# A change to a kernel

A Trainium2 kernel in raw Bass. Each change is traced through the code before it is run; then its result is given, and at the end why.

## The inputs

From the reference program:

~~~python
D_MODEL = 1024
BATCH = 1
SEQ = 256
DEPTH = 2
CONV_WIDTH = D_MODEL // 2
CONV_GROUPS = 8
CONV_K = 3
HEAD_DIM = 64
ATT_WIDTH = D_MODEL - CONV_WIDTH
ATT_HEADS = ATT_WIDTH // HEAD_DIM
IN_WIDTH = 3 * CONV_WIDTH + 3 * ATT_WIDTH
MOBA_BLOCK = 256
MOBA_TOPK = 3
QUERY_CHUNK = 32
ROPE_THETA = 10000.0
N_GROUPS = 4
EXPERTS_PER_GROUP = 4
N_EXPERTS = N_GROUPS * EXPERTS_PER_GROUP
TOP_K_IN_GROUP = 2
D_FF_EXPERT = D_MODEL // 4
EPS = 1e-6
NEG = -1e30
kernel_name = "hymba_conv_moba_hmoe_adaln"
_drawn_inputs = setup_inputs
def setup_inputs(seed: int = 0) -> dict:
    key = jax.random.key(seed)
    ks = jax.random.split(key, 24)
    f32 = jnp.float32
    D, L = D_MODEL, DEPTH
    def nrm(k, shape, s):
        return jax.random.normal(k, shape, f32) * s
    x = jax.random.normal(ks[0], (BATCH, SEQ, D), f32)
    c = jax.random.normal(ks[1], (BATCH, D), f32)
    offset = jax.random.randint(ks[2], (BATCH, 1), 0, 4096, dtype=jnp.int32)
    positions = offset + jnp.arange(SEQ, dtype=jnp.int32)[None, :]
    return {
        "x": x,
        "c": c,
        "positions": positions,
        "norm1_g": 1.0 + nrm(ks[3], (L, D), 0.02),
        "norm2_g": 1.0 + nrm(ks[4], (L, D), 0.02),
        "w_ada": nrm(ks[5], (L, D, 6 * D), 0.5 * D ** -0.5),
        "b_ada": nrm(ks[6], (L, 6 * D), 0.02),
        "w_in": nrm(ks[7], (L, D, IN_WIDTH), D ** -0.5),
        "conv_w": nrm(ks[8], (L, CONV_K, CONV_WIDTH), CONV_K ** -0.5),
        "q_norm_g": 1.0 + nrm(ks[9], (L, HEAD_DIM), 0.02),
        "k_norm_g": 1.0 + nrm(ks[10], (L, HEAD_DIM), 0.02),
        "conv_out_g": 1.0 + nrm(ks[11], (L, CONV_WIDTH), 0.02),
        "attn_out_g": 1.0 + nrm(ks[12], (L, ATT_WIDTH), 0.02),
        "w_out": nrm(ks[13], (L, D, D), D ** -0.5),
        "w_router_group": nrm(ks[14], (L, D, N_GROUPS), D ** -0.5),
        "b_router_group": nrm(ks[15], (L, N_GROUPS), 0.01),
        "w_router_expert": nrm(ks[16], (L, D, N_EXPERTS), D ** -0.5),
        "b_router_expert": nrm(ks[17], (L, N_EXPERTS), 0.01),
        "w_gate": nrm(ks[18], (L, N_EXPERTS, D, D_FF_EXPERT), D ** -0.5),
        "w_up": nrm(ks[19], (L, N_EXPERTS, D, D_FF_EXPERT), D ** -0.5),
        "w_down": nrm(ks[20], (L, N_EXPERTS, D_FF_EXPERT, D), D_FF_EXPERT ** -0.5),
    }
def setup_inputs(seed=0):
    import zlib
    import numpy as np
    out = dict(_drawn_inputs(seed))
    spreads = {}
    factors = {'norm1_g': 4.453,
     'norm2_g': 4.272,
     'q_norm_g': 8.0,
     'k_norm_g': 8.0,
     'conv_out_g': 6.026,
     'attn_out_g': 6.671,
     'b_router_group': 6.695,
     'b_router_expert': 8.0}
    for name, (base, spread) in spreads.items():
        noise = np.random.default_rng([zlib.crc32(name.encode()), seed]).standard_normal(out[name].shape)
        drawn = base * np.exp(spread * noise) if base else spread * noise
        out[name] = __import__('jax').numpy.asarray(drawn.astype(out[name].dtype))
    for name, factor in factors.items():
        out[name] = (out[name] * factor).astype(out[name].dtype)
    return out
~~~

## The kernel

This version passes the check below. Parts that the changes do not touch are left out, as marked.

~~~python
from contextlib import ExitStack
import concourse.bass as bass
import numpy as np
from concourse import mybir
ALU = mybir.AluOpType
ACT = mybir.ActivationFunctionType
AX = mybir.AxisListType
F32 = mybir.dt.float32
F32R = mybir.dt.float32r
I32 = mybir.dt.int32
P = 128
EPS = 1e-6
# ... lines 13 to 16 left out
TWO_PI_B = 0.00193500518798828125
TWO_PI_C = 2 * np.pi - TWO_PI_A - TWO_PI_B
PI_IN = 3.1415925
# ... lines 20 to 25 stand in the diff
def trunk(nc, x, c, positions, norm1_g, norm2_g, w_ada, b_ada, w_in, conv_w, q_norm_g, k_norm_g,
          conv_out_g, attn_out_g, w_out, w_rg, b_rg, w_re, b_re, w_gate, w_up, w_down, out):
    _, S, D = x.shape
    L = norm1_g.shape[0]
    CW = conv_out_g.shape[1]
    AW = attn_out_g.shape[1]
    HD = q_norm_g.shape[1]
    H = AW // HD
    NE, _, F = w_gate.shape[1:]
# ... lines 35 to 37 left out
    T = S // P
    KD = D // P
    KC = CW // P
    HH = HD // 2
    SCALE = float(HD) ** -0.5
    assert (S, D, CW, AW, HD, F, NG, EG) == (256, 1024, 512, 512, 64, 256, 4, 4)
# ... lines 44 to 49 left out
    wout_v = w_out.rearrange("l (s k p) n -> l s p k n", s=2, k=KC)
    ada_v = w_ada.rearrange("l (p k) n -> l p k n", k=KD)
# ... lines 52 to 55 left out
    with ExitStack() as ctx:
        def sb(name, shape, dt=F32):
            return ctx.enter_context(nc.sbuf_tensor(name, shape, dt))
        def sem(name):
            return ctx.enter_context(nc.semaphore(name))
        ps = ctx.enter_context(nc.psum_tensor("ps", [P, 8, 512], F32))
        raw = sb("raw", [P, RAW, 2048])
# ... lines 63 to 67 left out
        act_hi = sb("act_hi", [P, KD, S], F32R)
        act_lo = sb("act_lo", [P, KD, S], F32R)
        tokmaj = sb("tokmaj", [P, T, D])
        qkT = sb("qkT", [P, 2, H // 2, S])
        v_sb = sb("v_sb", [P, T, AW])
        cbc = sb("cbc", [P, 2, KC, S])
        cb, cc = cbc[:, 0, :, :], cbc[:, 1, :, :]
# ... lines 75 to 81 left out
        ones = sb("ones", [P, P])
# ... lines 83 to 86 left out
        c_rep = sb("c_rep", [P, KD, 32])
# ... lines 88 to 102 left out
        before = sb("before", [P, P])
# ... lines 104 to 124 left out
        hg = (qkT[:, :, :, :].rearrange("p w c s -> p (w c) s"),
# ... lines 126 to 134 left out
        r_land = qkT[:, :, :, :].rearrange("p w c s -> p (w c s)")
        rg_in = r_land[:, 0:64].rearrange("p (l h n) -> p l h n", l=L, h=2)
        re_in = r_land[:, 64:320].rearrange("p (l h n) -> p l h n", l=L, h=2)
        stage = qkT[:, :, :, :].rearrange("p w c s -> p (w c s)")
# ... lines 139 to 149 left out
        raw_full = [sem(f"raw_full{r}") for r in range(RAW)]
# ... lines 151 to 157 left out
        lo_done = sem("lo_done")
        unit_used = sem("unit_used")
        const_ready = sem("const_ready")
# ... lines 161 to 166 stand in the diff
        mod_ready = sem("mod_ready")
        sq_done = sem("sq_done")
        rstd_sum = sem("rstd_sum")
# ... lines 170 to 190 left out
        pT_done = sem("pT_done")
        pT_ready = sem("pT_ready")
        pv_done = sem("pv_done")
# ... lines 194 to 199 stand in the diff
        yatt_sum = sem("yatt_sum")
        yatt_root = sem("yatt_root")
        yatt_ready = sem("yatt_ready")
# ... lines 203 to 250 left out
        chunks = [("A0", 0), ("A1", 0)]
        for l in range(L):
            chunks += [("G", l), ("M", l), ("A", l + 1)] if l + 1 < L else [("G1", l), ("M", l), ("G2", l)]
        chunk_of = {q: i for i, q in enumerate(chunks)}
# ... lines 255 to 261 stand in the diff
            return (n + 1) % RING
        stream = [("a", 0, k) for k in range(4)] + [("w", 0, 0), ("w", 0, 1)]
        stream += [("a", 1, 0), ("a", 1, 1), ("w", 0, 2), ("a", 1, 2), ("a", 1, 3)]
        for l in range(L):
            stream += [("w", l, u) for u in range(3 if l == 0 else 2, 11)]
            g, late = chunk_of[("G" if l + 1 < L else "G1", l)], chunk_of[("A", l + 1) if l + 1 < L else ("G2", l)]
            stream += [("a", g, k) for k in range(chunk_units[g])]
            stream += [("w", l, u) for u in range(11, 16)]
            stream += [("a", chunk_of[("M", l)], k) for k in range(KD)]
            stream += [("a", late, k) for k in range(chunk_units[late])]
# ... lines 272 to 282 left out
        ring_slot, landed = {}, {}
        counts, pos = [0] * RAW, 0
        for unit in stream:
            if unit[0] == "x":
                continue
            r = pos % RAW
            counts[r] += 32 if unit[0] == "g" or unit[0] == "a" and unit[1] < 2 else 16
            ring_slot[unit], landed[unit] = r, counts[r]
# ... lines 291 to 295 left out
        def _(sp):
            def load(unit):
                kind, l, i = unit
                r = ring_slot[unit]
                dst = raw[:, r, :]
                if kind == "a":
                    which, layer = chunks[l]
                    row = ada_v[layer, :, i, :]
                    if which in ("A0", "A1"):
                        c0 = 512 * int(which == "A1")
                        for j in range(2):
                            sp.dma_start(dst.rearrange("p (j v n) -> p j v n", j=2, v=2)[:, j, :, :],
                                         ada_v[layer, :, 2 * i + j, 0:2 * D].rearrange("p (v n) -> p v n", v=2)
                                         [:, :, c0:c0 + 512]).then_inc(raw_full[r], 16)
# ... lines 310 to 314 left out
                    elif which == "G":
# ... lines 316 to 319 left out
                    sp.dma_start(dst, src).then_inc(raw_full[r], 16)
                elif kind == "w" and i < 12:
                    blk, half = in_unit(i)
                    step = 2 if unit == ("w", 0, 0) else 4
                    for k0 in range(0, 4, step):
                        sp.dma_start(dst.rearrange("p (k n) -> p k n", k=4)[:, k0:k0 + step, :],
                                     win_v[l, :, 4 * half + k0:4 * half + k0 + step, blk * 512:(blk + 1) * 512]
                                     ).then_inc(w_rest if k0 else raw_full[r], 16)
                elif kind == "w":
                    s, half = (i - 12) // 2, i % 2
                    sp.dma_start(dst.rearrange("p (k n) -> p k n", k=2),
                                 wout_v[l, s, :, 2 * half:2 * half + 2, :]).then_inc(raw_full[r], 16)
                elif kind == "g":
                    e, h = i
                    parts = dst.rearrange("p (g k f) -> p g k f", g=2, k=4)
                    for g, w in enumerate((gate_v, up_v)):
                        sp.dma_start(parts[:, g, :, :], w[l, e, h]).then_inc(raw_full[r], 16)
                else:
                    sp.dma_start(dst.rearrange("p (k n) -> p k n", k=2), down_v[l, i]
# ... lines 339 to 345 stand in the diff
                elif kind == "g":
                    sp.wait_ge(gu_used, 2 * (NP * l + i[0] // 2) + i[1] + 1)
                else:
                    sp.wait_ge(down_used, 2 * (NP * l + i // 2 + 1))
            def extra_loads(l):
                sp.wait_ge(over_known, l + 1)
                with sp.If(sp.value_load(over_i[0:1, l:l + 1], min_val=0, max_val=1) > 0):
                    sp.wait_ge(gu_used, 2 * NP * (l + 1))
                    for e in range(NE):
                        for part in range(3):
                            sp.wait_ge(x_used, 3 * NE * l + 3 * e + part)
                            if part < 2:
                                dst = stage.rearrange("p (g k f) -> p g k f", g=2, k=4)
                                for g, w in enumerate((gate_v, up_v)):
                                    sp.dma_start(dst[:, g, :, :], w[l, e, part]).then_inc(x_full, 16)
                            else:
                                sp.dma_start(stage.rearrange("p (k n) -> p k n", k=2), down_v[l, e]
                                             ).then_inc(x_full, 16)
                with sp.Else():
                    sp.sem_inc(x_full, X_LOADS)
            sp.dma_start(c_col[:, :], c.rearrange("a (p k) -> (a p) k", k=KD)).then_inc(c_landed, 16)
            holder = [None] * RAW
            for unit in stream:
                if unit[0] == "x":
                    extra_loads(unit[1])
                    continue
                r = ring_slot[unit]
                if holder[r] is not None:
                    wait_free(holder[r])
                holder[r] = unit
                load(unit)
            for t in range(T):
                sp.wait_ge(res_ready, T * (L - 1) + t + 1)
                sp.dma_start(out_v[:, t, :], res[:, t, :]).then_inc(out_done, 16)
            sp.wait_ge(out_done, 16 * T)
        @block.gpsimd
        def _(pool):
# ... lines 383 to 389 left out
            pool.memset(ones[:, :], 1.0)
# ... lines 391 to 410 left out
            pool.wait_ge(ada_used, units_before[1])
# ... lines 412 to 426 left out
            for l in range(L - 1):
                pool.wait_ge(mod_sum, steps_before[chunk_of[("G", l)]])
# ... lines 429 to 440 left out
            for g, kind in enumerate(("G1", "G2")):
                pool.wait_ge(mod_sum, steps_before[chunk_of[(kind, L - 1)]])
# ... lines 443 to 453 left out
        def _(act):
# ... lines 455 to 468 left out
            def split_half(l, i):
                n = HALVES * l + i
                unit = ("w", l, i // 2)
                r = ring_slot[unit]
                act.wait_ge(raw_full[r], landed[unit])
                if n == 1:
                    act.wait_ge(w_rest, 16)
                if n >= RING:
                    act.wait_ge(unit_used, n - RING + 1)
                if l > 0 and i < RING and slot(n) < 3:
                    act.wait_ge(scatter_done, (NP + 1) * l)
                elif l > 0 and i == 2:
                    act.wait_ge(scatter_done, (NP + 1) * l - 2)
                act.activation(whi[:, slot(n), :], raw[:, r, (i % 2) * 1024:(i % 2 + 1) * 1024], ACT.Copy
                               ).then_inc(hi_done, 1)
            def split(l, u):
                split_half(l, 2 * u)
                split_half(l, 2 * u + 1)
            def ada_out(kind, l):
                q = chunk_of[(kind, l)]
                act.wait_ge(ada_used, units_before[q + 1])
                if q > 0:
                    act.wait_ge(mod_sum, steps_before[q])
                if kind == "M":
                    act.wait_ge(gate_full, 16 * (l + 1))
                act.activation(mod_rows[:, :], ps[:, 6, :], ACT.Copy).then_inc(mod_evac, 1)
# ... lines 495 to 537 left out
            for l in range(L):
# ... lines 539 to 572 left out
                split(l, 5)
                qk_out(0)
                split(l, 6)
                qk_out(1)
                split(l, 7)
# ... lines 578 to 581 left out
                act.activation(cb, ps[:, 2:4, :].rearrange("p a (b s) -> p (a b) s", s=S),
                               ACT.Copy).then_inc(proj_evac, 1)
                split(l, 8)
                split(l, 9)
                act.wait_ge(unit_used, n0 + 16)
                act.activation(cc, ps[:, 4:6, :].rearrange("p a (b s) -> p (a b) s", s=S),
                               ACT.Copy).then_inc(proj_evac, 1)
                split(l, 10)
                act.wait_ge(rw_ready, 1)
                for w in range(2):
                    act.wait_ge(qkT_done, 2 * l + w + 1)
                    bank = (0, 2)[w]
                    act.activation(qkT[:, w, :, :],
                                   ps[:, bank:bank + 2, :].rearrange("p a (b s) -> p (a b) s", s=S),
# ... lines 596 to 598 left out
                split(l, 11)
                split_half(l, 24)
                pT_out(0)
                pT_out(1)
                split_half(l, 25)
                exps(2)
                exps(3)
                split(l, 13)
                pT_out(2)
                pT_out(3)
                split_half(l, 28)
                act.wait_ge(yconv_ready, l + 1)
                act.activation(cb, cc, ACT.Square).then_inc(csq_ready, 1)
                act.wait_ge(unit_used, n0 + 24)
                act.activation(v_sb[:, :, :], ps[:, 4:6, :], ACT.Copy).then_inc(proj_evac, 1)
                act.wait_ge(csum_done, l + 1)
                act.activation(cb[:, 0, :], ps[:, 7, S:2 * S], ACT.Sqrt, scale=1.0 / CW,
                               bias=eps_col).then_inc(croot, 1)
                split_half(l, 29)
# ... lines 618 to 624 stand in the diff
                    ins = act.activation(hf[:, KC + j, :], ps[:, 4 + j // 2, (j % 2) * S:(j % 2 + 1) * S],
# ... lines 626 to 631 stand in the diff
                               ).then_inc(rstd_sum, 1)
                root(m, 0)
                act.wait_ge(row_added, 4 * l + 3)
# ... lines 635 to 648 left out
                for pair, bank in ((1, 5), (3, 1)):
                    act.wait_ge(xT_done, 4 * m + pair + 1)
                    for j in (2 * pair, 2 * pair + 1):
                        ins = act.activation(hf[:, j, :], ps[:, bank, (j % 2) * S:(j % 2 + 1) * S],
# ... lines 653 to 659 left out
                act.activation(logit4, ps[:, 4, 0:S], ACT.Copy).then_inc(rows_ready, 1)
                if l + 1 < L:
                    ada_out("A", l + 1)
                def piece_out(q, g):
                    act.wait_ge(gather_done, 4 * (NQ * l + q) + g + 1)
                    bank = g if q == 0 else 1
                    for j in range(2):
                        k = 2 * g + j
                        ins = act.activation(hg[q % 2][:, k, :], ps[:, bank, j * S:(j + 1) * S], ACT.Identity,
# ... lines 669 to 732 left out
        def _(dve):
# ... lines 734 to 743 left out
            def split_half(l, i):
                n = HALVES * l + i
                dve.wait_ge(hi_done, n + 1)
                dve.tensor_tensor(wlo[:, slot(n), :],
                                  raw[:, ring_slot[("w", l, i // 2)], (i % 2) * 1024:(i % 2 + 1) * 1024],
                                  whi[:, slot(n), :].bitcast(F32), ALU.subtract).then_inc(lo_done, 1)
            def split(l, u):
                split_half(l, 2 * u)
                split_half(l, 2 * u + 1)
# ... lines 753 to 756 left out
            def token_scale(m, t):
# ... lines 758 to 763 left out
                dve.tensor_scalar(dst, src, stat[:, t:t + 1], None, ALU.mult).then_inc(xn_ready[t], 1)
# ... lines 765 to 795 left out
            dve.tensor_tensor(r_sum[:, :], ident[:, 0:NR], ident[:, 32:32 + NR], ALU.add).then_inc(rsum_ready, 1)
# ... lines 797 to 807 left out
            def first_modulation(a):
                dve.wait_ge(mod_sum, a + 1)
                ks = slice(4 * a, 4 * a + 4)
                dve.tensor_tensor(mod_t[:, 0, :, ks], ps[:, 7, 0:8].rearrange("p (j v) -> p v j", v=2),
                                  mod_col[:, 0, ks, 0:2].rearrange("p j v -> p v j"), ALU.add).then_inc(mod_read, 1)
                dve.wait_ge(mod_read, a + 1)
# ... lines 814 to 816 left out
            def modulation(kind, l):
                h = 0 if kind == "A" else 1
                step = steps_before[chunk_of[(kind, l)]]
                dve.wait_ge(mod_sum, step + 1)
                dve.tensor_tensor(mod_t[:, h, :, :].rearrange("p v (a j) -> p v a j", a=2),
                                  ps[:, 7, 0:16].rearrange("p (j v a) -> p v a j", j=4, v=2),
                                  mod_col[:, h, :, 6 * l + 3 * h:6 * l + 3 * h + 2]
                                  .rearrange("p (a j) v -> p v a j", a=2), ALU.add).then_inc(mod_read, 1)
                dve.wait_ge(mod_read, step + 1)
                dve.scalar_tensor_tensor(out=mod_t[:, h, 1, :], in0=mod_t[:, h, 1, :], scalar=1.0,
                                         in1=mod_col[:, h, :, (6 + h) * L + l], op0=ALU.add, op1=ALU.mult
                                         ).then_inc(mod_ready, 1)
            def gate_row(kind, l):
                q = chunk_of[(kind, l)]
                width = 512 if kind == "G" else 256
                dve.wait_ge(ada_used, units_before[q + 1])
                dve.wait_ge(gate_bias, 32 * (L - 1) + 16 * (gates_before[q] - L + 2) if kind != "G" else 32 * (l + 1))
# ... lines 834 to 852 left out
            for l in range(L):
# ... lines 854 to 874 left out
                def head_squares(w):
# ... lines 876 to 880 left out
                    dve.tensor_reduce(stat[:, 4:36].rearrange("p (t w h) -> p w t h", t=T, w=2)[:, w, :, :],
                                      squares.rearrange("p (t h d) -> p t h d", t=T, d=HD),
                                      AX.X, ALU.add).then_inc(qk_sum, 1)
# ... lines 884 to 889 left out
                for t in range(T):
# ... lines 891 to 904 left out
                    ins = dve.tensor_tensor(q4[:, :, 1, :], xc[:, :, 1, :], xs[:, :, 0, :], ALU.add)
                    ins.then_inc(rope_done, 1)
                    dve.wait_ge(rope_done, T * l + t + 1)
                    split(l, 8 + t)
                split(l, 10)
                def softmax_max(u):
# ... lines 911 to 913 left out
                    link(dve.scalar_tensor_tensor(out=rows, in0=ps[:, b0:b0 + 2, 0:384], scalar=SCALE,
                                                  in1=mask[:, :].unsqueeze(1).to_broadcast([P, 2, 384]),
                                                  op0=ALU.mult, op1=ALU.add))
# ... lines 917 to 921 left out
                def heads_out(a):
                    dve.wait_ge(pv_done, 2 * l + a + 1)
                    dve.tensor_tensor(
# ... lines 925 to 927 left out
                        .to_broadcast([P, T, 4, HD]), ALU.mult).then_inc(yatt_raw, 1)
# ... lines 929 to 931 left out
                split(l, 11)
                dve.wait_ge(proj_evac, 5 * l + 4)
                dve.wait_ge(unit_used, n0 + 20)
                dve.tensor_tensor(cg[:, :, 2:S + 2], cc,
                                  ps[:, 4:6, :].rearrange("p a (b s) -> p (a b) s", s=S), ALU.mult
                                  ).then_inc(gated_done, 1)
                split(l, 12)
# ... lines 939 to 941 left out
                for j in range(KC):
                    taps = [mix_col[:, j, 2 * L + 3 * l + k:2 * L + 3 * l + k + 1] for k in range(3)]
                    link(dve.tensor_scalar(cc[:, j, :], cg[:, j, 0:S], taps[0], None, ALU.mult))
                    for k in (1, 2):
# ... lines 946 to 952 stand in the diff
                dve.wait_ge(croot, l + 1)
                link(dve.reciprocal(cb[:, 1, :], cb[:, 0, :]))
                for j in range(KC):
                    ins = dve.scalar_tensor_tensor(out=cc[:, j, :], in0=cc[:, j, :],
                                                   scalar=mix_col[:, j, l:l + 1], in1=cb[:, 1, :],
                                                   op0=ALU.mult, op1=ALU.mult)
                link(ins)
                link(dve.tensor_copy(act_hi[:, 0:KC, :], cc))
                dve.tensor_tensor(act_lo[:, 0:KC, :], cc, act_hi[:, 0:KC, :].bitcast(F32),
# ... lines 962 to 965 left out
                for t in range(T):
                    ins = dve.tensor_tensor_reduce(out=tokmaj[:, t, AW:2 * AW], in0=tokmaj[:, t, 0:AW],
                                                   in1=tokmaj[:, t, 0:AW], scale=1.0, scalar=0.0,
                                                   op0=ALU.mult, op1=ALU.add, accum_out=stat[:, t:t + 1])
                ins.then_inc(yatt_sum, 1)
                split_half(l, 29)
                dve.wait_ge(yatt_root, l + 1)
                link(dve.reciprocal(stat[:, 0:2], stat[:, 2:4]))
                for t in range(T):
# ... lines 975 to 987 stand in the diff
                    dve.tensor_tensor(res[:, t, cols], res[:, t, cols], tokmaj[:, t, cols], ALU.add
                                      ).then_inc(row_added, 1)
                m = 2 * l + 1
                dve.wait_ge(gate_full, 16 * (l + 1))
                dve.wait_ge(row_done, 2 * l + 1)
                residual(0, 0)
                residual(0, 1)
                dve.wait_ge(row_done, 2 * l + 2)
# ... lines 996 to 1001 stand in the diff
                link(square_sum(1, slice(512, D), stat[:, 61:62]))
                dve.wait_ge(sq_done, l + 1)
                dve.tensor_tensor(stat[:, 1:2], stat[:, 60:61], stat[:, 61:62], ALU.add).then_inc(rstd_sum, 1)
# ... lines 1005 to 1007 left out
                dve.tensor_scalar(tokmaj[:, 1, 0:512].rearrange("p (k q) -> p q k", k=4),
                                  res[:, 1, 0:512].rearrange("p (q k) -> p q k", k=4),
                                  stat[:, 1:2], None, ALU.mult).then_inc(xn_ready[1], 1)
                dve.wait_ge(mod_ready, m + 2)
                for pair, bank in ((0, 4), (2, 0)):
                    dve.wait_ge(xT_done, 4 * m + pair + 1)
                    for j in (2 * pair, 2 * pair + 1):
                        ins = dve.tensor_scalar(hf[:, j, :], ps[:, bank, (j % 2) * S:(j % 2 + 1) * S],
                                                mod_t[:, 1, 1, j:j + 1], mod_t[:, 1, 0, j:j + 1],
                                                ALU.mult, ALU.add)
# ... lines 1018 to 1028 left out
                link(dve.tensor_tensor(lg[:, :, :], ps[:, 5, 0:64].rearrange("p (t n) -> p t n", t=T)[:, :, 0:NR],
                                       r_b[:, l, :].unsqueeze(1).to_broadcast([P, T, NR]), ALU.add))
# ... lines 1031 to 1035 left out
                link(dve.tensor_tensor(tie, tie,
                                       tri[:, :, :].unsqueeze(1).to_broadcast([P, T * (NG + 1), EG, EG]),
                                       ALU.mult))
                link(dve.tensor_tensor(beat, beat, tie, ALU.add))
                link(dve.tensor_reduce(rnk[:, :, :].rearrange("p t n -> p (t n)")
                                       .rearrange("p (g e) -> p g e", e=EG), beat, AX.X, ALU.add))
# ... lines 1042 to 1044 left out
                dve.scalar_tensor_tensor(out=asg[:, :, :].rearrange("p t (g e) -> p t g e", e=EG),
                                         in0=rank_e, scalar=2.0, in1=in_group, op0=ALU.is_lt, op1=ALU.mult
# ... lines 1047 to 1135 left out
                with dve.If(dve.value_load(over_i[0:1, l:l + 1], min_val=0, max_val=1) > 0):
# ... lines 1137 to 1140 left out
                    x_link(dve.tensor_tensor(pick[:, 0, :, :], pick[:, 0, :, :], combine[:, :, :], ALU.mult))
                    for e in range(NE):
                        dve.wait_ge(x_sil, NE * l + e + 1)
                        for t in range(T):
                            ins = dve.scalar_tensor_tensor(out=hid[:, t, :], in0=ps[:, t, F:2 * F],
                                                           scalar=pick[:, 0, t, e:e + 1], in1=sil[:, t, :],
                                                           op0=ALU.mult, op1=ALU.mult)
                        ins.then_inc(x_hid, 1)
                    dve.wait_ge(x_used, 3 * NE * (l + 1))
                    for t in range(T):
                        x_link(dve.tensor_tensor(y_f.rearrange("p (a b) -> p a b", a=2), ps[:, 4 + 2 * t:6 + 2 * t, :],
                                                 gates[:, 1, :].rearrange("p (a b) -> p a b", a=2), ALU.mult))
                        dve.tensor_tensor(res[:, t, :], res[:, t, :], y_f, ALU.add).then_inc(x_added, 1)
# ... lines 1154 to 1163 left out
        def _(pe):
            def ada_acc(kind, l, ks):
                q = chunk_of[(kind, l)]
                if ks[0] == 0 and q > 0:
                    pe.wait_ge(mod_evac, steps_before[q])
                    if gates_before[q]:
                        pe.wait_ge(gate_row_ready, gates_before[q])
                for k in ks:
                    unit = ("a", q, k)
                    pe.wait_ge(raw_full[ring_slot[unit]], landed[unit])
                    if kind in ("G1", "G2"):
                        for j in range(2):
                            for i in range(4):
                                c0 = j * D + 256 * i
                                ins = pe.matmul(ps[32 * i:32 * i + 32, 6, 0:256], c_rep[:, 2 * k + j, :],
                                                raw[:, ring_slot[unit], c0:c0 + 256],
                                                start=(k == 0 and j == 0), stop=(k == 3 and j == 1),
                                                skip_group_check=True)
                        ins.then_inc(ada_used, 1)
                        continue
                    for i in range(4):
# ... lines 1185 to 1192 stand in the diff
                    pe.wait_ge(mod_read, a)
                for j in range(4):
                    ins = pe.matmul(ps[:, 7, 2 * j:2 * j + 2], mod_rows[:, j * P:(j + 1) * P], rowsel2[:, :],
                                    start=True, stop=True)
                ins.then_inc(mod_sum, 1)
            def ada_cols(kind, l):
                q = chunk_of[(kind, l)]
                pe.wait_ge(mod_evac, steps_before[q] + 1)
                if steps_before[q] > 0:
                    pe.wait_ge(mod_read, steps_before[q])
                for j in range(4):
                    rows = mod_rows[:, j * P:(j + 1) * P] if kind == "A" else mod_rows[:, j::4]
                    ins = pe.matmul(ps[:, 7, 4 * j:4 * j + 4], rows, rowsel[:, :], start=True, stop=True)
                ins.then_inc(mod_sum, 1)
            def spin(bank, n):
                for _ in range(n):
                    pe.matmul(ps[:, bank, 0:P], ident[:, :], ones[:, :], start=True, stop=True)
            def long_spin(bank, n):
                for _ in range(n):
                    pe.matmul(ps[:, bank, 0:384], ident[:, :], mask[:, :], start=True, stop=True)
            def first_transposes(banks):
                for t in range(T):
                    pe.wait_ge(xn_ready[t], 1)
                    for bank in banks:
                        for j in (2 * bank, 2 * bank + 1):
                            ins = pe.transpose(ps[:, bank, (j % 2) * S + t * P:(j % 2) * S + (t + 1) * P],
                                               tokmaj[:, t, j * P:(j + 1) * P], ident[:, :])
                        if t == T - 1:
                            ins.then_inc(xT_done, 1)
            def transposes(m, banks=(0, 1, 2, 3)):
                for t in range(T):
                    if m == 2 * L - 1 and t > 0:
                        spin(7, 4)
                    pe.wait_ge(xn_ready[t], m + 1)
                    for pair, bank in enumerate(banks):
                        if m % 2 and t == T - 1 and pair == 2:
                            pe.wait_ge(xn_upper, m // 2 + 1)
                        for j in (2 * pair, 2 * pair + 1):
                            ins = pe.transpose(ps[:, bank, (j % 2) * S + t * P:(j % 2) * S + (t + 1) * P],
# ... lines 1232 to 1243 left out
            ada_acc("A0", 0, range(0, 1))
            pe.wait_ge(lines_in, 16 * NLINES)
            for h in range(2):
                for k in range(KD):
                    rows = mod_lines[:, k * P:(k + 1) * P] if h == 0 else mod_lines[:, (k // 4) * 512 + k % 4:
                                                                                  (k // 4 + 1) * 512:4]
                    c0 = 8 * L * (KD * h + k)
                    pe.transpose(ps[:, 4, c0:c0 + 8 * L], rows, ident[0:8 * L, 0:8 * L])
            for j in range(KC):
                c0 = 16 * L * KD + 5 * L * j
# ... lines 1254 to 1256 left out
            ada_acc("A0", 0, range(1, 3))
            first_transposes((0, 1))
            ada_acc("A0", 0, range(3, 4))
# ... lines 1260 to 1262 left out
            for l in range(L):
# ... lines 1264 to 1287 left out
                for u in range(6):
# ... lines 1289 to 1293 left out
                    for half in range(2):
                        if i == 0:
                            pe.wait_ge(act_ready, 4 * l + 2 * part + half + 1)
# ... lines 1297 to 1342 left out
                for half in range(4):
                    in_half(12 + half, 4, 2 * half, True)
                gate_kind = "G" if l + 1 < L else "G1"
                half_units = chunk_units[chunk_of[(gate_kind, l)]] // 2
                ada_acc(gate_kind, l, range(0, half_units))
# ... lines 1348 to 1350 left out
                ada_acc(gate_kind, l, range(half_units, 2 * half_units))
# ... lines 1352 to 1355 left out
                for half in range(3):
                    in_half(16 + half, 4, 2 * half, True)
# ... lines 1358 to 1365 left out
                for half in range(3):
                    in_half(20 + half, 4, 2 * half, False)
                probs_T(2)
# ... lines 1369 to 1383 stand in the diff
                    for p, (pa, pw) in enumerate(PASSES):
                        for n in ns:
                            ins = pe.matmul(ps[:, 2 * t + n, :], acts[pa][:, k, t * P:(t + 1) * P],
                                            w[pw][:, n * 512:(n + 1) * 512], start=(k == 0 and p == 0),
                                            stop=(k == KD - 1 and p == 2))
                    return ins
                pe.wait_ge(ymc_ready, l + 1)
                pe.wait_ge(yatt_raw, 2 * (l + 1))
                for half in range(4):
# ... lines 1393 to 1400 stand in the diff
                                a0 = (j % 2) * S + t * P
                                ins = pe.transpose(ps[:, 4 + j // 2, a0:a0 + P], tokmaj[:, t, j * P:(j + 1) * P],
                                                   ident[:, :])
                        ins.then_inc(yT_done, 1)
                pe.wait_ge(yma_ready, l + 1)
# ... lines 1406 to 1414 stand in the diff
                if l + 1 < L:
                    ada_acc("A", l + 1, range(0, 4))
                else:
                    ada_acc("G2", l, range(0, 2))
                transposes(m, (4, 5, 0, 1))
                if l + 1 < L:
                    ada_acc("A", l + 1, range(4, 6))
                pe.wait_ge(rw_ready, 1)
                for k in range(KD):
# ... lines 1424 to 1429 left out
                    ins = pe.matmul(ps[i:i + 32, 4, 0:S], r_w[:, l, k, :], hf[:, k, :], start=(k < 4),
                                    stop=(k >= 4), skip_group_check=True)
# ... lines 1432 to 1439 left out
                if l + 1 < L:
                    ada_acc("A", l + 1, range(6, 8))
                    spin(7, 2)
                else:
                    ada_acc("G2", l, range(2, 4))
                    spin(7, 2)
                pe.wait_ge(asg_ready, l + 1)
                pe.matmul(ps[:, 5, 0:T * NE], before[:, :], asg[:, :, :].rearrange("p t e -> p (t e)"), start=True,
                          stop=False, skip_group_check=True)
                pe.matmul(ps[:, 5, NE:2 * NE], ones[:, :], asg[:, 0, :], start=False, stop=True,
                          skip_group_check=True).then_inc(place_done, 1)
                for t in range(T):
                    ins = pe.matmul(ps[:, 4, 64:64 + NE], ones[:, :], asg[:, t, :], start=(t == 0),
                                    stop=(t == T - 1))
                ins.then_inc(count_done, 1)
                if l + 1 < L:
                    ada_cols("A", l + 1)
# ... lines 1457 to 1469 left out
                def gate_up(p, h):
# ... lines 1471 to 1474 left out
                    for i in range(2):
                        unit = ("g", l, (2 * p + i, h))
                        pe.wait_ge(raw_full[ring_slot[unit]], landed[unit])
                        ws.append(raw[:, ring_slot[unit], :].rearrange("p (g k f) -> p g k f", g=2, k=4))
                    for kk in range(4):
# ... lines 1480 to 1482 left out
                        for i in range(2):
                            c0 = (p % 2) * P + i * SLOTS
                            ins = pe.matmul(ps[i * SLOTS:(i + 1) * SLOTS, 0, :], hg[p // 2 % 2][:, k, c0:c0 + SLOTS],
                                            ws[i][:, :, kk, :], start=(k == 0), stop=(k == KD - 1),
                                            skip_group_check=True)
# ... lines 1488 to 1494 left out
                def down(p):
# ... lines 1496 to 1498 left out
                    for i in range(2):
                        unit = ("d", l, 2 * p + i)
                        pe.wait_ge(raw_full[ring_slot[unit]], landed[unit])
# ... lines 1502 to 1579 left out
                with pe.If(pe.value_load(over_i[0:1, l:l + 1], min_val=0, max_val=1) > 0):
# ... lines 1581 to 1588 left out
                    for e in range(NE):
                        loads = X_LOADS * l + 16 * 5 * e
                        for half in range(2):
                            pe.wait_ge(x_full, loads + 32 * (half + 1))
# ... lines 1593 to 1621 left out
def kernel(**inputs):
# ... lines 1623 to 1626 left out
    for name in _INS:
        a = np.ascontiguousarray(inputs[name])
        arrays[f"in_{name}_dram"] = a
        args.append(nc.dram_tensor(f"in_{name}_dram", a.shape, mybir.dt.from_np(a.dtype),
                                   kind="ExternalInput").ap())
# ... lines 1632 to 1636 left out
~~~

## The check

Each version is built for the chip and then run in the instruction-level simulator with its race detector on. The run must end, and the outputs must be finite and agree with the reference within bounds. A version can fail by a data race, a semaphore race, a deadlock, NaN or inf, wrong values, a read of memory that it has not written, or a refusal by the build. The simulator fills memory that was never written with NaN and refuses most reads of bytes that still belong to an earlier tile.

## Change 1, to the kernel above

~~~diff
--- before.py
+++ after.py
@@ -20,6 +20,7 @@
 BIG = 4096.0
 RING = 6
 RAW = 10
+SUM_FROM = 4
 SLOTS = 64
 PAIR_BANK = (0, 2, 0, 2)
 PASSES = ((0, 0), (0, 1), (1, 0))
@@ -161,6 +162,7 @@
         rowsel_ready = sem("rowsel_ready")
         crep_ready = sem("crep_ready")
         ada_used = sem("ada_used")
+        acc_used = sem("acc_used")
         mod_evac = sem("mod_evac")
         mod_sum = sem("mod_sum")
         mod_read = sem("mod_read")
@@ -194,6 +196,7 @@
         yconv_ready = sem("yconv_ready")
         csq_ready = sem("csq_ready")
         csum_done = sem("csum_done")
+        csq_added = sem("csq_added")
         croot = sem("croot")
         ymc_ready = sem("ymc_ready")
         yatt_raw = sem("yatt_raw")
@@ -255,7 +258,10 @@
         steps_before = [sum(1 for kind, _ in chunks[:i] if kind[0] != "G") for i in range(len(chunks))]
         gates_before = [sum(1 for kind, _ in chunks[:i] if kind[0] == "G") for i in range(len(chunks))]
         chunk_units = [4 if kind in ("A0", "A1", "G1", "G2") else KD for kind, _ in chunks]
-        units_before = [sum(chunk_units[:i]) for i in range(len(chunks) + 1)]
+        pe_steps = [SUM_FROM + 1 if kind == "M" else n for (kind, _), n in zip(chunks, chunk_units)]
+        units_before = [sum(pe_steps[:i]) for i in range(len(chunks) + 1)]
+        sum_units = KD - SUM_FROM
+        acc = qkT[:, :, :, :].rearrange("p w c s -> p (w c s)")
         def in_unit(u):
             return (IN_ORDER[u % 3], u // 3) if u < 6 else (IN_ORDER[u // 2], u % 2)
         def slot(n):
@@ -339,7 +345,9 @@
                                  ).then_inc(raw_full[r], 16)
             def wait_free(unit):
                 kind, l, i = unit
-                if kind == "a":
+                if kind == "a" and chunks[l][0] == "M" and i >= SUM_FROM:
+                    sp.wait_ge(acc_used, sum_units * chunks[l][1] + i - SUM_FROM + 1)
+                elif kind == "a":
                     sp.wait_ge(ada_used, units_before[l] + i + 1)
                 elif kind == "w":
                     sp.wait_ge(lo_done, HALVES * l + 2 * i + 2)
@@ -618,7 +626,6 @@
                 act.wait_ge(yatt_sum, l + 1)
                 act.activation(stat[:, 2:4], stat[:, 0:2], ACT.Sqrt, scale=1.0 / AW,
                                bias=eps_col).then_inc(yatt_root, 1)
-                ada_out("M", l)
                 split_half(l, 30)
                 act.wait_ge(yT_done, l + 1)
                 for j in range(KC):
@@ -626,6 +633,7 @@
                                          ACT.Copy, scale=mix_col[:, j, L + l:L + l + 1])
                 ins.then_inc(yf_ready, 1)
                 split_half(l, 31)
+                ada_out("M", l)
                 m = 2 * l + 1
                 act.wait_ge(row_added, 4 * l + 2)
                 act.activation(tokmaj[:, 0, :], res[:, 0, :], ACT.Square, accum_out=stat[:, 0:1]
@@ -946,7 +954,12 @@
                         link(dve.scalar_tensor_tensor(out=cc[:, j, :], in0=cg[:, j, k:k + S], scalar=taps[k],
                                                       in1=cc[:, j, :], op0=ALU.mult, op1=ALU.add))
                 dve.tensor_tensor(cc, cc, cb, ALU.mult).then_inc(yconv_ready, 1)
-                split(l, 13)
+                split_half(l, 26)
+                dve.wait_ge(csq_ready, l + 1)
+                dve.tensor_tensor(cb[:, 0:2, :], cb[:, 0:2, :], cb[:, 2:4, :], ALU.add).then_inc(csq_added, 1)
+                dve.wait_ge(csq_added, 2 * l + 1)
+                dve.tensor_tensor(cb[:, 0, :], cb[:, 0, :], cb[:, 1, :], ALU.add).then_inc(csq_added, 1)
+                split_half(l, 27)
                 split_half(l, 28)
                 dve.wait_ge(exp_done, 4 * (l + 1))
                 link(dve.reciprocal(stat[:, 20:36], stat[:, 20:36]))
@@ -975,13 +988,26 @@
                     ins = dve.tensor_scalar(tokmaj[:, t, 0:AW], tokmaj[:, t, 0:AW], stat[:, t:t + 1], None,
                                             ALU.mult)
                 ins.then_inc(yatt_ready, 1)
+                def add_units(ks):
+                    for k in ks:
+                        unit = ("a", chunk_of[("M", l)], k)
+                        r = ring_slot[unit]
+                        dve.wait_ge(raw_full[r], landed[unit])
+                        if k == SUM_FROM:
+                            ins = dve.tensor_scalar(acc, raw[:, r, :], c_rep[:, k, 0:1], None, ALU.mult)
+                        else:
+                            dve.wait_ge(acc_used, sum_units * l + k - SUM_FROM)
+                            ins = dve.scalar_tensor_tensor(out=acc, in0=raw[:, r, :], scalar=c_rep[:, k, 0:1],
+                                                           in1=acc, op0=ALU.mult, op1=ALU.add)
+                        ins.then_inc(acc_used, 1)
+                add_units((4, 5))
                 split_half(l, 30)
-                modulation("M", l)
                 dve.wait_ge(yf_ready, l + 1)
                 link(dve.tensor_copy(act_hi[:, KC:KD, :], hf[:, KC:KD, :]))
                 dve.tensor_tensor(act_lo[:, KC:KD, :], hf[:, KC:KD, :], act_hi[:, KC:KD, :].bitcast(F32),
                                   ALU.subtract).then_inc(yma_ready, 1)
                 split_half(l, 31)
+                add_units((6, 7))
                 def residual(t, n):
                     cols = slice(n * 512, (n + 1) * 512)
                     link(dve.tensor_tensor(tokmaj[:, t, cols], ps[:, 2 * t + n, :], gates[:, 0, cols], ALU.mult))
@@ -996,6 +1022,7 @@
                 residual(1, 0)
                 dve.wait_ge(rstd_root, T * m + 1)
                 dve.reciprocal(stat[:, 0:1], stat[:, 2:3]).then_inc(rstd_ready, 1)
+                modulation("M", l)
                 dve.wait_ge(unit_used, n0 + 32)
                 residual(1, 1)
                 dve.wait_ge(row_added, 4 * l + 4)
@@ -1185,8 +1212,15 @@
                         row = 2 * k + i // 2 if q < 2 else k
                         ins = pe.matmul(ps[32 * i:32 * i + 32, 6, :], c_rep[:, row, :],
                                         raw[:, ring_slot[unit], i * 512:(i + 1) * 512],
-                                        start=(k == 0), stop=(k == chunk_units[q] - 1), skip_group_check=True)
+                                        start=(k == 0), stop=(kind != "M" and k == chunk_units[q] - 1),
+                                        skip_group_check=True)
                     ins.then_inc(ada_used, 1)
+            def ada_sum(l):
+                pe.wait_ge(acc_used, sum_units * (l + 1))
+                for i in range(4):
+                    ins = pe.matmul(ps[32 * i:32 * i + 32, 6, :], ones[:, 0:32], acc[:, i * 512:(i + 1) * 512],
+                                    start=False, stop=True, skip_group_check=True)
+                ins.then_inc(ada_used, 1)
             def first_cols(a):
                 pe.wait_ge(mod_evac, a + 1)
                 if a > 0:
@@ -1369,15 +1403,13 @@
                 probs_T(3)
                 in_half(23, 4, 6, False)
                 ada_acc("M", l, range(0, 2))
-                pe.wait_ge(csq_ready, l + 1)
-                for j in range(KC):
-                    ins = pe.matmul(ps[:, 7, S:2 * S], ones[:, :], cb[:, j, :], start=(j == 0), stop=(j == KC - 1))
-                ins.then_inc(csum_done, 1)
+                pe.wait_ge(csq_added, 2 * (l + 1))
+                pe.matmul(ps[:, 7, S:2 * S], ones[:, :], cb[:, 0, :], start=True, stop=True).then_inc(csum_done, 1)
                 pe.wait_ge(pT_ready, 4 * (l + 1))
                 pe.wait_ge(proj_evac, 5 * (l + 1))
                 values(0)
                 values(1)
-                ada_acc("M", l, range(2, 8))
+                ada_acc("M", l, range(2, SUM_FROM))
                 def out_half(s, half, t, ns):
                     w = wait_half(l, 24 + 4 * s + half)
                     k = 4 * s + half
@@ -1393,8 +1425,7 @@
                     for t in range(T):
                         ins = out_half(0, half, t, (0, 1))
                     ins.then_inc(unit_used, 1)
-                    if half == 0:
-                        ada_cols("M", l)
+                    if half == 1:
                         pe.wait_ge(yatt_ready, l + 1)
                         for j in range(KC):
                             for t in range(T):
@@ -1406,9 +1437,11 @@
                 for half in range(4):
                     ins = out_half(1, half, 0, (0, 1))
                 ins.then_inc(row_done, 1)
+                ada_sum(l)
                 for half in range(4):
                     ins = out_half(1, half, 1, (0,))
                 ins.then_inc(row_done, 1)
+                ada_cols("M", l)
                 for half in range(4):
                     out_half(1, half, 1, (1,)).then_inc(unit_used, 1)
                 m = 2 * l + 1
~~~

### Trace

1. Hunks in order.
- `SUM_FROM = 4`; new semaphores `acc_used` and `csq_added`.
- `pe_steps` replaces `chunk_units` inside `units_before`; `acc` is a view of all of `qkT`.
- SP frees M units 4..7 by `acc_used`.
- ACT: `ada_out("M", l)` moves below `split_half(l, 31)`.
- DVE: two in-place adds on `cb`; `add_units` into `acc`; `modulation("M", l)` moves below the `rstd_ready` increment.
- PE: M's `stop` flag is dropped; `ada_sum` writes bank 6; there is one csum matmul; `ada_acc("M")` stops at 4; the yT transposes move to half 1; `ada_cols("M")` (bank 7, columns 0:16) moves after the second `row_done`.

2. Counts. `chunks` is A0, A1, G, M, A, G1, M, G2, so `chunk_units` is 4,4,8,8,8,4,8,4. `pe_steps` is 4,4,8,5,8,4,5,4, and `units_before` is 0,4,8,16,21,29,33,38,42. For M, PE increments `ada_used` at k=0..3 and once in `ada_sum`, which makes 5. `ada_out("M", 0)` waits 21, the value `ada_sum` reaches. SP for M unit 3 of layer 0 waits 16+3+1=20, which is right. For units 4..7, `acc_used` targets are 1..4 at l=0 and 5..8 at l=1. DVE gives four per layer.

3. Shape and value of `acc`. `qkT` is [P,2,4,256], so 2048 fp32, the width of `raw[:, r, :]`. The old matmul gave the sum over p of `c_rep[p,k,m]*raw[p,n]`. The new one multiplies by `c_rep[:, k, 0:1]` and sums over p with `ones[:, 0:32]`. For q=3 and 6 the old `row` is `k`, so the same row is read. The values agree up to rounding. All operands are fp32 in SBUF starting at partition 0, and the DVE scalar is [P,1].

4. Is `qkT` dead when `acc` is written? Score matmuls read it. DVE passed `dve.wait_ge(exp_done, 4 * (l + 1))` before `add_units`, and the exps follow all the scores. The later writer, `piece_out` into `hg`, waits `gather_done`, a PE increment later in program order than `ada_sum`. Matmuls complete in program order, as the Trainium skill's TensorE page states. k=5, 6 and 7 each wait for the previous `acc_used`. This use is ordered.

5. Bank 6. M's group starts at k=0 with `start=True` and stays open until `ada_sum` with `start=False`. Between them PE writes banks 0..3 (`out_half`), 4 and 5 (yT) and 7 (csum). `ada_sum` waits `acc_used` 4(l+1). The printed lines put no other `start` in bank 6.

6. The `cb` reduction. DVE waits `csq_ready`, adds 2:4 into 0:2, waits `csq_added` 2l+1, and adds again. PE waits 2(l+1), then reads `cb[:, 0, :]`. ACT overwrites that row only after `csum_done`. Does the wait for `csq_ready` close a cycle? ACT needs halves 26..28 first; half 28 needs `unit_used` n0+23, so PE half 22. DVE released half 22 in `split(l, 11)`, earlier. No cycle appears in the printed lines.

7. SP ring, l=0. M4's predecessor ten back is G7, M5's w11, M6's w12 and M7's w13 (halves 26, 27, split before `add_units`). So `add_units((4,5))` and `((6,7))` can be fed. On PE, `out_half(1, ...)` needs lo half 31, which DVE splits before `add_units((6, 7))`.

8. The late chain. DVE finishes `acc`; `ada_sum` runs; ACT, after `split_half(l, 31)`, evacuates and increments `mod_evac`; `ada_cols` runs after the second `row_done` and increments `mod_sum`. DVE's `modulation` waits `mod_sum` after `rstd_root`, and ACT's root follows its `ada_out`. No cycle.

9. Bank 7 after the move. `ada_cols("M")` writes `ps[:, 7, 0:16]`, and DVE reads it in `modulation` (`ps[:, 7, 0:16]`, then `mod_read`). Which PE write of bank 7 comes next, and what holds it? For l=0 it is `spin(7, 2)` after the transposes. Those waited `xn_ready[1]`, incremented by DVE after `modulation`, so that one is ordered.

10. For l=1, m=3=2L-1. `transposes(3, (4, 5, 0, 1))` at t=1 runs `spin(7, 4)` before `pe.wait_ge(xn_ready[t], m + 1)`. `spin` writes `ps[:, 7, 0:128]`, over columns 0:16. The PE waits between `ada_cols("M", 1)` and this spin are:
- `ada_acc("G2", ...)`: `mod_evac`, `gate_row_ready` for G1, and `raw_full` for G2 units 0 and 1, whose slots were held by w14 and w15;
- `xn_ready[0]` at 4.
None of the first group needs the M `mod_read`.

11. Can `xn_ready[0]` carry the order? On DVE the reciprocal of `stat[:, 0:1]` increments `rstd_ready` before `modulation("M", l)`, and the printed DVE lines scale only token tile 1 there. Token tile 0 is scaled from `rstd_ready` by an engine whose lines (ACT 635 to 648) are left out. A `rstd_ready` consumer has no need of the later `modulation`. DVE's wait for `mod_sum` therefore lies on no path to PE's spin. Before the change, `modulation("M", l)` stood before the `yma_ready` increment, and PE waits `yma_ready` before `out_half(1, ...)`, which ordered the read ahead of the spin. The move removed that edge.

12. Consequence: a PE write and a DVE read of the same bytes of bank 7, in all quadrants, unordered. The Trainium skill's PSUM page says that such a bank and quadrant overlap raises a collision and can give wrong data.

13. Ranking. Counts, the `acc` alias, the ring and the `cb` reduction all close. The open item is bank 7 in the last layer. The forecast is a data race between `spin(7, 4)` and `modulation("M", 1)`. What remains uncertain is the unprinted producer of `xn_ready[0]`.

Verdict before the run: it fails with a data race (chance of passing: 27 in 100).

### Result

The version failed with a data race.

~~~text
PsumBankConflict: PSUM bank conflict (core 0): PE WRITE(ps) and the earlier DVE READ(ps) both use PSUM bank 7, partitions 0-31, and nothing orders them: the earlier instruction is DVE instruction #394 and engine PE is only synchronized with DVE instructions through #393.
Prior Instruction I-2582 : DVE TensorTensor wait:S[mod_sum]>=5 out=[dt.float32@mod_t_set+16:[[32, 128], [1, 16]]] in=[dt.float32@ps_set+3584:[[4096, 128], [1, 4], [4, 4]], dt.float32@mod_col_set+137:[[256, 128], [1, 2], [16, 8]]] op=AluOpType.add  update:S[mod_read]++1
Current Instruction I-5805 :  PE Matmult out=[dt.float32@ps_set+3584:[[4096, 128], [1, 128]]] in=[dt.float32@ones_set:[[128, 128], [1, 128]], dt.float32@ident_set:[[128, 128], [1, 128]]] start_tensor_calc=True stop_tensor_calc=True tile_size=(128, 128) tile_position=(0, 0) 
~~~

## Trying a fix

Step 10 found it. DVE #394, waiting `mod_sum` >= 5, is the first operation of `modulation("M", 1)`; PE's 128-column write is `spin(7, 4)`. PE is synchronized only through DVE #393. PE must wait for `mod_read` at `steps_before` 4 plus 1, or 5.

~~~diff
--- before.py
+++ after.py
@@ -1257,4 +1257,5 @@
                 for t in range(T):
                     if m == 2 * L - 1 and t > 0:
+                        pe.wait_ge(mod_read, steps_before[chunk_of[("M", L - 1)]] + 1)
                         spin(7, 4)
                     pe.wait_ge(xn_ready[t], m + 1)
~~~

`mod_read` reaches 5 only when the bank 7 read completes, so the spin follows it. PE has already issued `ada_cols("M", 1)` and both `row_done` increments, and DVE reaches `modulation` before needing `xn_ready[1]` or later PE work, so no cycle appears. In layer 0, `xn_ready[1]` already orders `spin(7, 2)`. The remaining risk is a second race, hidden until now, around the moved steps or in left-out lines. Chance of passing: 86 in 100.

The patched version passed the check.

The run confirms that the wait for 5 closes the bank 7 race and deadlocks nothing; the patched version was not run on a chip. It cures the fault; the spin can no longer start before that read has completed. Placing the spin below its `xn_ready[t]` wait would also order it. The forecast's "before needing `xn_ready[1]`" is wrong: DVE increments that semaphore, and PE waits for it.

## Why change 1 failed

The deciding rule is in the Trainium skill's PSUM page: accesses by two engines to one bank and quadrant must be kept apart. Before the change, the `yma_ready` increment behind `modulation("M", l)` protected these lines.

On a chip an overlap raises `PSUM_COLLISION` and corrupts reads, and a spin that lands first overwrites the sums DVE needs. Whether the timing overlaps is not run.

The trace in hindsight. Steps 10 and 11 decided it, and they hold. Recounted: `units_before` is 0,4,8,16,21,29,33,38,42; half 28 needs 28-6+1=23; G2 units 0 and 1 follow w14 and w15. Step 11 left the producer of `xn_ready[0]` open, since its lines are not printed; the message settles that it gives PE no order with the read. Step 10's list of PE waits omits any inside `wait_half`, which `out_half` calls and whose lines are left out; the message shows that none of them orders the spin after the read. Step 5's list of PE writes omits those of `values(0)` and `values(1)`, whose lines are also left out. Step 4's order of scores and exps and step 7's ring both lean partly on left-out lines. The patched version passes with the `acc` alias, the ring and the `cb` sums unchanged, so the check finds no fault in them.

To carry over. When an access to a PSUM bank is moved later past a semaphore increment, find each later access by another engine, read or write, to that bank in the same quadrants, filler matmuls included, and confirm that some wait before it still covers the moved access in every layer, the last one's special branch too.
